# A change to a kernel

A Trainium2 kernel in Tile. Each change is traced through the code before it is run; then its result is given, and at the end why.

## The inputs

From the reference program:

~~~python
D_MODEL = 1024
BATCH = 1
SEQ = 512
DEPTH = 2
GRID_W = 64
CTX_LEN = 256
HEAD_DIM = 64
NORM_EPS = 1e-6
POOL_WIDTH = D_MODEL // 4
POOL_WINDOWS = (2, 4, 8, 16)
POOL_GROUP = POOL_WIDTH // 4
GLA_WIDTH = D_MODEL // 4
GLA_DK = 64
GLA_DV = 64
GLA_HEADS = GLA_WIDTH // GLA_DV
GLA_GATE_RANK = 16
GLA_GATE_NORM = 16.0
GLA_CHUNK = 64
ATTN_WIDTH = D_MODEL // 2
ATTN_Q_HEADS = ATTN_WIDTH // HEAD_DIM
ATTN_KV_HEADS = ATTN_Q_HEADS // 4
ATTN_KV_WIDTH = ATTN_KV_HEADS * HEAD_DIM
Q_BLOCK = 128
ROPE_THETA = 10000.0
MLP_HIDDEN = 4 * D_MODEL
IN_SIZES = (POOL_WIDTH,
            GLA_HEADS * GLA_DK, GLA_HEADS * GLA_DK,
            GLA_WIDTH, GLA_WIDTH,
            GLA_GATE_RANK, GLA_GATE_RANK,
            ATTN_WIDTH, ATTN_KV_WIDTH, ATTN_KV_WIDTH)
IN_WIDTH = sum(IN_SIZES)
MIX_WIDTH = POOL_WIDTH + GLA_WIDTH + ATTN_WIDTH
kernel_name = "hybrid_pool_gla_gqa_prefix_dit"
_drawn_inputs = setup_inputs
def setup_inputs(seed: int = 0) -> dict:
    key = jax.random.key(seed)
    ks = jax.random.split(key, 20)
    D = D_MODEL
    nrm = lambda k, shape, scale: jax.random.normal(k, shape, jnp.float32) * scale
    return {
        "x": nrm(ks[0], (BATCH, SEQ, D), 1.0),
        "c": nrm(ks[1], (BATCH, D), 1.0),
        "ctx": nrm(ks[2], (BATCH, CTX_LEN, D), 1.0),
        "c_ctx": nrm(ks[3], (D,), 1.0),
        "w_mod": nrm(ks[4], (DEPTH, D, 6 * D), 0.5 * D ** -0.5),
        "b_mod": nrm(ks[5], (DEPTH, 6 * D), 0.01),
        "g_mix": 1.0 + nrm(ks[6], (DEPTH, D), 0.05),
        "w_in": nrm(ks[7], (DEPTH, D, IN_WIDTH), D ** -0.5),
        "w_pool": nrm(ks[8], (DEPTH, 4, POOL_GROUP, POOL_GROUP), POOL_GROUP ** -0.5),
        "s_pool": 1.0 + nrm(ks[9], (DEPTH, POOL_WIDTH), 0.1),
        "w_gate": nrm(ks[10], (DEPTH, 2, GLA_GATE_RANK, GLA_HEADS * GLA_DK), GLA_GATE_RANK ** -0.5),
        "b_gate": nrm(ks[11], (DEPTH, 2, GLA_HEADS * GLA_DK), 0.1),
        "g_gla": 1.0 + nrm(ks[12], (DEPTH, GLA_DV), 0.05),
        "g_q": 1.0 + nrm(ks[13], (DEPTH, HEAD_DIM), 0.05),
        "g_k": 1.0 + nrm(ks[14], (DEPTH, HEAD_DIM), 0.05),
        "w_out": nrm(ks[15], (DEPTH, MIX_WIDTH, D), MIX_WIDTH ** -0.5),
        "g_mlp": 1.0 + nrm(ks[16], (DEPTH, D), 0.05),
        "w_up": nrm(ks[17], (DEPTH, D, MLP_HIDDEN), D ** -0.5),
        "w_down": nrm(ks[18], (DEPTH, MLP_HIDDEN, D), MLP_HIDDEN ** -0.5),
        "g_final": 1.0 + nrm(ks[19], (D,), 0.05),
    }
def setup_inputs(seed=0):
    import zlib
    import numpy as np
    out = dict(_drawn_inputs(seed))
    spreads = {}
    factors = {'ctx': 2.845,
     'g_mix': 3.336,
     's_pool': 3.017,
     'b_gate': 8.0,
     'g_gla': 8.0,
     'g_q': 8.0,
     'g_k': 8.0,
     'g_mlp': 3.409}
    for name, (base, spread) in spreads.items():
        noise = np.random.default_rng([zlib.crc32(name.encode()), seed]).standard_normal(out[name].shape)
        drawn = base * np.exp(spread * noise) if base else spread * noise
        out[name] = __import__('jax').numpy.asarray(drawn.astype(out[name].dtype))
    for name, factor in factors.items():
        out[name] = (out[name] * factor).astype(out[name].dtype)
    return out
~~~

## The kernel

This version passes the check below. Parts that the changes do not touch are left out, as marked.

~~~python
from contextlib import ExitStack
import numpy as np
import concourse.bass as bass
import concourse.tile as tile
from concourse import mybir
from concourse.masks import make_identity
from concourse._compat import with_exitstack
F32 = mybir.dt.float32
F32R = mybir.dt.float32r
I32 = mybir.dt.int32
AF = mybir.ActivationFunctionType
ALU = mybir.AluOpType
AX = mybir.AxisListType
D = 1024
NL = 512
NC = 256
NT = NL + NC
KT = 8
HID = 4096
EPS = 1e-6
LEVELS = (64, 32, 16, 8, 4, 2, 1)
C_GV, C_GG, C_R, C_AQ = 768, 1024, 1280, 1312
@with_exitstack
def hybrid_kernel(ctx, tc, x, c, cx, c_ctx, w_mod, b_mod, g_mix, w_in, w_pool, s_pool, w_gate, b_gate,
                  g_gla, g_q, g_k, w_out, g_mlp, w_up, w_down, g_final, k_mask, k_rope, k_edge, k_invw, out):
    nc = tc.nc
    V, A, G, T = nc.vector, nc.scalar, nc.gpsimd, nc.tensor
    const = ctx.enter_context(tc.tile_pool(name="const", bufs=1))
    lay = ctx.enter_context(tc.tile_pool(name="lay", bufs=1))
    wp = ctx.enter_context(tc.tile_pool(name="wp", bufs=5))
    sp = ctx.enter_context(tc.tile_pool(name="sp", bufs=32))
    mp = ctx.enter_context(tc.tile_pool(name="mp", bufs=2))
    dp = ctx.enter_context(tc.tile_pool(name="dp", bufs=1, space=bass.MemoryType.DRAM))
    pa = ctx.enter_context(tc.tile_pool(name="pa", bufs=2, space=bass.MemoryType.PSUM))
    pb = ctx.enter_context(tc.tile_pool(name="pb", bufs=3, space=bass.MemoryType.PSUM))
    pc = ctx.enter_context(tc.tile_pool(name="pc", bufs=1, space=bass.MemoryType.PSUM))
    uid = [0]
    def nm(s):
        uid[0] += 1
        return f"{s}_{uid[0]}"
    def slot(s, dt=F32, w=NT):
        return sp.tile([128, w], dt, tag="S", name=nm(s))
    def psA(s):
        return pa.tile([128, 1024], F32, tag="pa", name=nm(s))
    def psB(s):
        return pb.tile([128, 512], F32, tag="pb", name=nm(s))
    def psC(s):
        return pc.tile([128, 512], F32, tag="pc", name=nm(s))
    def sub_lo(lo, full, hi):
        V.tensor_tensor(lo, full, hi.bitcast(F32), ALU.subtract)
    A.preload_act_table_set("natural_log_exp_and_others")
    crow = slot("crow", w=128)[0:16]
    nc.sync.dma_start(crow[0:8], c[0].rearrange("(a b) -> a b", b=128))
    nc.sync.dma_start(crow[8:16], c_ctx.rearrange("(a b) -> a b", b=128))
    ident = const.tile([128, 128], F32, name="ident")
    make_identity(nc, ident)
    mhalf = const.tile([128, 1], F32, name="mhalf")
# ... lines 58 to 65 stand in the diff
        A.activation(tmp, tmp, AF.Ln, bias=one)
        A.activation(tmp, tmp, AF.Exp, scale=-1.0)
        V.tensor_tensor(dst, src, tmp, ALU.mult)
    sstat = const.tile([128, KT, 32], F32, name="sstat")
    V.memset(sstat, 0.0)
    pcv = psB("pcv")
    T.transpose(pcv[:, 0:16], crow, ident[0:16, 0:16])
    cvec = const.tile([128, 16], F32, name="cvec")
    V.tensor_copy(cvec, pcv[:, 0:16])
    stmp = const.tile([128, 16], F32, name="stmp")
# ... lines 76 to 78 left out
    vec = const.tile([128, 2 * NV], F32, name="vec")
    edge = const.tile([128, 2, 2, 8], F32, name="edge")
    invw = const.tile([128, 2], F32, name="invw")
    def load_params(l):
        prow = slot("prow", w=128)[0:NV]
# ... lines 84 to 87 left out
        pv = psB("pv")
        T.transpose(pv[:, 0:NV], prow, ident[0:NV, 0:NV])
        V.tensor_copy(vec[:, l * NV:(l + 1) * NV], pv[:, 0:NV])
    def wload(src):
        shp = [128] + list(src.shape[1:])
        n = int(np.prod(shp[1:]))
        raw = wp.tile([128, n], F32, tag="raw", name=nm("raw"), bufs=3)
        rv = raw.rearrange("p (a b) -> p a b", b=shp[2])
        nc.sync.dma_start(rv, src)
        hi = wp.tile([128, n], F32R, tag="hi", name=nm("whi"))
        lo = wp.tile([128, n], F32R, tag="lo", name=nm("wlo"))
# ... lines 99 to 107 left out
    def wrows(w, r0):
        hi, lo = wload(w[r0:r0 + 128, :].rearrange("p (a n) -> p a n", a=1))
# ... lines 110 to 112 left out
    def modulation_round(l, r, modT, rp=None, rtag="raw", rbufs=3):
        pm = psC("pm")
        for k in range(KT):
            yield
            for h in range(2):
                raw = (rp or wp).tile([128, 1024], F32, tag=rtag, name=nm("rawm"), bufs=rbufs)
                c0 = r * 2048 + h * 1024
# ... lines 120 to 124 left out
        for j in range(4):
            c0 = r * 2048 + j * 512
            nc.scalar.dma_start(brow[32 * j:32 * j + 32], b_mod[l, c0:c0 + 512].partition_broadcast(32))
        V.tensor_tensor(brow, pm, brow, ALU.add)
        pt = psC("pt")
        for cc in range(4):
            T.transpose(pt[:, cc * 128:(cc + 1) * 128], brow[:, cc * 128:(cc + 1) * 128], ident)
# ... lines 132 to 135 left out
                for jj in range(2):
                    row = 32 * (jj + (2 if r == 2 else 0)) + s
                    nc.scalar.dma_start(gaD[l, which, s:s + 1, jj * 512:(jj + 1) * 512], brow[row:row + 1, :])
    def mod_vec(modT, idx, s):
        r, j0 = idx // 2, (idx % 2) * 2
        return modT[:, r, j0:j0 + 2, :, s]
    def load_ga(l, which, s):
        t = bp.tile([128, D], F32, tag="ga", name=nm("ga"), bufs=2)
        nc.scalar.dma_start(t, gaD[l, which, s].partition_broadcast(128))
        return t
# ... lines 146 to 155 stand in the diff
        ss = mp.tile([128, 1], F32, tag="ss", name=nm("ss"))
        A.activation(xn, xt, AF.Square, accum_out=ss)
        return xn, rstd_of(ss, D, "rstd")
    def norm_transpose(tiles, getx, hT, sc, sh):
        for t0 in range(0, len(tiles), 2):
            pair = tiles[t0:t0 + 2]
            s = 0 if pair[0] < 4 else 1
            xns = []
            for t in pair:
                xt = getx(t)
                xn, r = norm_rows(xt)
                V.tensor_scalar(xn, xt, r, None, ALU.mult)
                xns.append(xn)
            col = pair[0] * 128
            for k2 in range(0, KT, 2):
                ps = psB("ptr")
                for kk in range(2):
                    for i, xn in enumerate(xns):
                        T.transpose(ps[:, kk * 256 + i * 128:kk * 256 + (i + 1) * 128],
                                    xn[:, (k2 + kk) * 128:(k2 + kk + 1) * 128], ident)
                full = bp.tile([128, 512], F32, tag="full", name=nm("full"), bufs=2)
                for kk in range(2):
# ... lines 178 to 181 left out
                    hi, lo = hT[k]
                    A.activation(hi[:, col:col + 256], f, AF.Copy)
                    (V if kk else G).tensor_tensor(lo[:, col:col + 256], f, hi[:, col:col + 256].bitcast(F32), ALU.subtract)
    def new_hT(s):
        return [(slot(s + "h", F32R), slot(s + "l", F32R)) for _ in range(KT)]
    def passes(wh, wl, hh, hl):
        return ((wh, hh), (wh, hl), (wl, hh))
    def fm_matmul(ps, wk, hT, nk, lat, ctxs):
        for k in range(nk):
            wh, wl = wk(k)
            hh, hl = hT[k]
            for i, (a, b) in enumerate(passes(wh, wl, hh, hl)):
                st, sp_ = (k == 0 and i == 0), (k == nk - 1 and i == 2)
                if lat:
                    T.matmul(ps[:, 0:NL], a, b[:, 0:NL], start=st, stop=sp_)
                if ctxs:
                    T.matmul(ps[:, NL:NT], a, b[:, NL:NT], start=st, stop=sp_)
    def tm_matmul(ps, t, wk, hT, nk, c0=0, n=None):
        for k in range(nk):
            wh, wl = wk(k)
            hh, hl = hT[k]
            sl = slice(t * 128, (t + 1) * 128)
            for i, (a, b) in enumerate(((hh, wh), (hl, wh), (hh, wl))):
                bb = b if n is None else b[:, c0:c0 + n]
# ... lines 206 to 216 stand in the diff
        o = l * NV
        L["spoolT"], L["bgT"] = vec[:, o + 16:o + 18], vec[:, o + 18:o + 22]
        wg = ta.tile([32, 2, 256], F32, tag="wg", name=nm("wg"))
        G.memset(wg, 0.0)
        for d in range(2):
            nc.scalar.dma_start(wg[16 * d:16 * d + 16, d, :], w_gate[l, d])
        wpl = lay.tile([128, 2, 128], F32, tag="wpl", name=nm("wpl"))
        G.memset(wpl, 0.0)
        for g in range(4):
            hh = 64 * (g % 2)
            nc.scalar.dma_start(wpl[hh:hh + 64, g // 2, hh:hh + 64], w_pool[l, g])
        gr = ta.tile([128, 3, 64], F32, tag="gr", name=nm("gr"))
# ... lines 229 to 231 left out
        rq = ta.tile([128, 2, 4, 64], F32, name=nm("rq"))
        for i, dst in ((1, rq), (2, rk)):
            g_ = gr[:, i]
            G.tensor_tensor(dst[:, 0], rk[:, 0], g_.unsqueeze(1).to_broadcast([128, 4, 64]), ALU.mult)
# ... lines 236 to 241 left out
        L.update(mask=mask, wg=wg, wpl=wpl, gr=gr, rq=rq, rk=rk)
# ... lines 243 to 255 left out
    def run(g):
        for _ in g:
            pass
    def merge(main, other, ratio):
        acc = 0.0
        for _ in main:
# ... lines 262 to 274 left out
    MODS = [None, None]
    for l in range(2):
        both = l == 0
# ... lines 278 to 285 left out
        if l == 0:
            xstack = ExitStack()
            bp = xstack.enter_context(tc.tile_pool(name="np", bufs=1))
# ... lines 289 to 294 left out
            for t0 in range(0, 6, 2):
# ... lines 296 to 301 left out
                for k2 in range(0, KT, 2):
# ... lines 303 to 307 left out
                    for kk in range(2):
                        dst = xT[k2 + kk][:, t0 * 128:t0 * 128 + 256]
# ... lines 310 to 317 left out
            for s, c0, c1 in ((0, 0, NL), (1, NL, NT)):
                for k in range(KT):
                    hi, lo = hT[k]
                    f = xT[k]
                    sc_, sh_ = scT[:, 0, s, k:k + 1], shT[:, 0, s, k:k + 1]
# ... lines 323 to 335 left out
        mods = mod_rest(0, MODS[0]) if both else iter(())
        tstack = ExitStack()
        LT = layer_tables(l, tstack.enter_context(tc.tile_pool(name=f"ta{l}", bufs=1)))
        spoolT, bgT, wg, wpl, gr, rq, rk, mask = (
# ... lines 340 to 342 left out
        gp = gstack.enter_context(tc.tile_pool(name=f"gp{l}", bufs=1))
        GU = gp.tile([128, 6, 544], F32, tag="GU", name=nm("GU"))
        def gslot(s, tag, dt=F32, bufs=1, w=NT):
            return gp.tile([128, w], dt, tag=tag, name=nm(s), bufs=bufs)
# ... lines 347 to 356 left out
        gq, gk = [None, None], [None, None]
        for pr in range(2):
            for qk in range(2):
# ... lines 360 to 363 left out
                dst = slot("gk" if isk else "gq")
# ... lines 365 to 372 left out
        rT = gp.tile([32, NT], F32, tag="gt", name=nm("rT"), bufs=6)
        ps = psA("rT")
# ... lines 375 to 387 left out
        def gla_thread():
            ncl = 6 if both else 4
            NA = ncl * 128
            BS = []
            scanm = gslot("scanm", "gt", bufs=6, w=NT + 1)
            G.memset(scanm, 1.0)
            G.memset(scanm[:, 0:NT + 1:128], 0.0)
            for pr in range(2):
                bs = []
                for d in range(2):
                    yield
                    ps = psA("z")
                    lw = wg[:, d, pr * 128:(pr + 1) * 128]
                    T.matmul(ps[:, 0:NL], lw, rT[:, 0:NL], start=True, stop=True)
                    T.matmul(ps[:, NL:NT], lw, rT[:, NL:NT], start=True, stop=True)
                    z = gslot("z", "gt", bufs=6)
                    e = gslot("e", "gt", bufs=6)
                    A.activation(z, ps[:, 0:NT], AF.Identity, bias=bgT[:, 2 * d + pr:2 * d + pr + 1])
                    V.scalar_tensor_tensor(e, z, -1.0, z, ALU.mult, ALU.max)
                    A.activation(e, e, AF.Exp, scale=-1.0)
                    A.activation(e, e, AF.Ln, bias=one)
                    V.scalar_tensor_tensor(z, z, 0.0, e, ALU.min, ALU.subtract)
                    b_ = slot("b")
                    if d == 0:
                        V.tensor_tensor_scan(b_, scanm[:, 0:NT], z, 0.0, ALU.mult, ALU.add)
                    else:
# ... lines 414 to 427 stand in the diff
                    ebl = mp.tile([128, 6], F32, tag="ebl", name=nm("ebl"))
                    A.activation(ebl.unsqueeze(2), bl, AF.Exp, scale=1.0 / 16)
                    kb = gslot("kb", "gt", bufs=6)
                    kb3 = kb.rearrange("p (c i) -> p c i", i=128)
# ... lines 432 to 460 stand in the diff
                        s = LEVELS[li]
                        n = NA // (2 * s)
                        xq = gslot("xq", "gt", bufs=6) if pr == 0 else slot("xq")
                        bF4 = bF[:, 0:NA].rearrange("p (n u s) -> p n u s", u=2, s=s)
                        bB4 = bB[:, 0:NA].rearrange("p (n u s) -> p n u s", u=2, s=s)
                        xq4 = xq[:, 0:NA].rearrange("p (n u s) -> p n u s", u=2, s=s)
                        refF = bF4[:, :, 0, s - 1:s].to_broadcast([128, n, s])
                        refB = bB4[:, :, 1, 0:1].to_broadcast([128, n, s])
                        G.tensor_tensor(xq4[:, :, 1], bF4[:, :, 1], refF, ALU.subtract)
                        G.tensor_tensor(xq4[:, :, 0], bB4[:, :, 0], refB, ALU.subtract)
                        A.activation(xq[:, 0:NA], xq[:, 0:NA], AF.Exp, scale=1.0 / 16)
                        V.tensor_tensor(xq[:, 0:NA], xq[:, 0:NA], q_[:, 0:NA], ALU.mult)
                        if s > 1:
                            xk = gslot("xk", "gt", bufs=6) if pr == 0 else slot("xk")
                            xk4 = xk[:, 0:NA].rearrange("p (n u s) -> p n u s", u=2, s=s)
                            G.tensor_tensor(xk4[:, :, 0], refF, bF4[:, :, 0], ALU.subtract)
                            G.tensor_tensor(xk4[:, :, 1], refB, bB4[:, :, 1], ALU.subtract)
                            A.activation(xk[:, 0:NA], xk[:, 0:NA], AF.Exp, scale=1.0 / 16)
                            V.tensor_tensor(xk[:, 0:NA], xk[:, 0:NA], k_[:, 0:NA], ALU.mult)
                        else:
# ... lines 481 to 504 stand in the diff
                    A.activation(t_[:, 0:NA], bs[d][:, 0:NA], AF.Exp, scale=1.0 / 16)
                    V.tensor_tensor(t_[:, 0:NA], t_[:, 0:NA], q_[:, 0:NA], ALU.mult)
                    qe.append(t_)
                ot = gslot("o", "gt", bufs=6) if pr == 0 else slot("o")
                for c0, cn in ((0, 4), (4, 2)):
                    if c0 >= ncl:
                        continue
                    ps = psA("o")
                    for ci in range(cn):
                        cc = c0 + ci
# ... lines 515 to 524 stand in the diff
                    ov = ot[:, c0 * 128:(c0 + cn) * 128]
                    pv_ = ps.rearrange("p (h c e) -> p c h e", h=2, e=64)[:, 0:cn]
                    ov4 = ov.rearrange("p (c h e) -> p c h e", h=2, e=64)
                    A.activation(ov4, pv_, AF.Square)
                    ss = mp.tile([128, m], F32, tag="ssg", name=nm("ssg"))
                    V.tensor_reduce(ss, ov.rearrange("p (m e) -> p m e", e=64), AX.X, ALU.add)
                    r = rstd_of(ss, 64, "rsg")
                    V.tensor_tensor(ov4, pv_, r.rearrange("p (c h) -> p c h", h=2).unsqueeze(3).to_broadcast([128, cn, 2, 64]), ALU.mult)
# ... lines 533 to 538 stand in the diff
        pmt = []
        def qview(t, hp):
            c0 = (t % 3) * 256 + (hp % 2) * 128
            return Uq[hp // 2][t // 3][:, c0:c0 + 128]
        def vview(t, kv):
            c0 = (t % 3) * 256 + kv * 128
            return Uv[t // 3][:, c0:c0 + 128]
        def rope_mult(v, tab, tmp, nt, nh):
            for half in range(2):
                for z in range(2):
                    d0 = half * 32 + z * 16
                    s0 = half * 32 + (1 - z) * 16
                    G.tensor_tensor(tmp[:, :, :, d0:d0 + 16], v[:, :, :, s0:s0 + 16],
                                    tab[:, 1, :, d0:d0 + 16].unsqueeze(2).to_broadcast([128, nt, nh, 16]), ALU.mult)
            V.tensor_tensor(v, v, tab[:, 0].unsqueeze(2).to_broadcast([128, nt, nh, 64]), ALU.mult)
            V.tensor_tensor(v, v, tmp, ALU.add)
        def head_norm(v, sq, nh, post=None):
            A.activation(sq, v, AF.Square)
            ss = mp.tile([128, nh], F32, tag="ssa", name=nm("ssa"))
            V.tensor_reduce(ss, sq, AX.X, ALU.add)
            r = rstd_of(ss, 64, "rsa", post)
            V.tensor_tensor(v, v, r.unsqueeze(2).to_broadcast([128, nh, 64]), ALU.mult)
        def a_thread():
# ... lines 562 to 583 left out
            for cb in range(2):
                wk = wcols(W, C_AQ + cb * 256, 256, 2)
                for t in live:
# ... lines 587 to 594 left out
                    if t % 3 == 2 or t == live[-1]:
                        nt = t % 3 + 1
# ... lines 597 to 609 left out
            for bp_ in range(2):
# ... lines 611 to 622 left out
                else:
                    V.tensor_tensor(sb[:, 2:790], sa[:, 1:789], sa[:, 3:791], ALU.add)
                    V.tensor_tensor(sa[:, 4:788], sb[:, 2:786], sb[:, 6:790], ALU.add)
                    V.tensor_tensor(sb[64:128, 8:784], sa[64:128, 4:780], sa[64:128, 12:788], ALU.add)
                for rows, s_ in ((slice(0, 64), sa), (slice(64, 128), sb)):
                    for c0, cn, d0 in (((8, NL, 0), (528, NC, NL)) if both else ((8, NL, 0),)):
                        G.tensor_tensor(s_[rows, c0:c0 + 8], s_[rows, c0:c0 + 8], edge[rows, bp_, 0], ALU.mult)
                        G.tensor_tensor(s_[rows, c0 + cn - 8:c0 + cn], s_[rows, c0 + cn - 8:c0 + cn], edge[rows, bp_, 1], ALU.mult)
                        V.scalar_tensor_tensor(m_[rows, d0:d0 + cn], s_[rows, c0:c0 + cn], invw[rows, bp_:bp_ + 1],
                                               pt[rows, c0:c0 + cn], ALU.mult, ALU.subtract)
                pmt.append(m_)
                yield
        mixT = [None] * KT
        def mix_new(k):
            mixT[k] = (slot("mixh", F32R), slot("mixl", F32R))
            return mixT[k]
        def pool_thread():
            for bp_ in range(2):
                m_ = pmt[bp_]
                hi, lo = mix_new(bp_)
                ps = psA("pool")
                T.matmul(ps[:, 0:NL], wpl[:, bp_], m_[:, 0:NL], start=True, stop=True)
                if both:
                    T.matmul(ps[:, NL:NT], wpl[:, bp_], m_[:, NL:NT], start=True, stop=True)
                V.tensor_scalar(m_[:, 0:N_], ps[:, 0:N_], spoolT[:, bp_:bp_ + 1], None, ALU.mult)
                A.activation(hi[:, 0:N_], m_[:, 0:N_], AF.Copy)
# ... lines 649 to 654 stand in the diff
                T.transpose(ps[:, t * 128:(t + 1) * 128], UKt[0][:, t * 128:(t + 1) * 128], ident)
            for kv in range(2):
                kh, kl = slot("kh", F32R), slot("kl", F32R)
                src = ps[64 * kv:64 * kv + 64, 0:NT]
                A.activation(kh[0:64], src, AF.Copy)
                sub_lo(kl[0:64], src, kh[0:64])
# ... lines 661 to 666 stand in the diff
            for s in range(2 if both else 1):
# ... lines 668 to 674 stand in the diff
                    for i, t in enumerate(tiles):
                        lq = qs[:, t * 128:(t + 1) * 128]
                        sv = sc_[:, i * NC:(i + 1) * NC]
                        T.matmul(sv, lq, kh[:, NL:NT], start=True, stop=False)
# ... lines 679 to 687 stand in the diff
                for t in tiles:
                    lq = qs[:, t * 128:(t + 1) * 128]
                    sc_ = psA("sc")
                    for z0, zn in ((0, NL), (NL, NC)):
# ... lines 692 to 704 stand in the diff
            for s in range(2 if both else 1):
                pts, sm = P[s]
                nt = len(pts)
                kts = list(range(6)) if s == 0 else [4, 5]
                nq = nt * 128
                av_ = psC("av")
                for ki, kt in enumerate(kts):
# ... lines 712 to 719 stand in the diff
                    T.matmul(av_[:, 0:nq], vst, ph[:, 0:nq], start=(ki == 0), stop=False)
# ... lines 721 to 742 stand in the diff
        def q_stack(hp):
            mix_new(4 + hp)
            pq = [psB("qT"), psB("qT")] if both else [psB("qT")]
            for t in live:
                T.transpose(pq[t // 4][:, (t % 4) * 128:(t % 4 + 1) * 128], qview(t, hp), ident)
            for hh in range(2):
                qs = slot("qs", F32R)
                for i, pq_ in enumerate(pq):
                    n0, n1 = (0, NL) if i == 0 else (NL, NT)
                    src = pq_[64 * hh:64 * hh + 64, 0:n1 - n0]
# ... lines 753 to 773 stand in the diff
            for t in live:
# ... lines 775 to 803 stand in the diff
        for p2 in range(len(live) // 2):
            XP[p2] = bp.tile([128, 2, D], F32, tag=f"X{p2}", name=nm("X"))
            t0 = 2 * p2 * 128
            src = xD[t0:t0 + 256] if l else (x[0, t0:t0 + 256] if p2 < 2 else cx[0])
            nc.scalar.dma_start(XP[p2], src.rearrange("(t p) d -> p t d", p=128))
            X[2 * p2], X[2 * p2 + 1] = XP[p2][:, 0], XP[p2][:, 1]
        ga = [load_ga(l, 0, s) for s in range(2 if both else 1)]
        for cb in range(4):
            wk = wcols(w_out[l], cb * 256, 256, 2)
            sl = slice(cb * 256, (cb + 1) * 256)
            pa_ = [psA("op"), psA("op")] if cb % 2 else None
            for p2 in range(len(live) // 2):
                ps = pa_[p2 // 2][:, (p2 % 2) * 512:(p2 % 2) * 512 + 512] if cb % 2 else psB("op")
# ... lines 817 to 820 left out
                V.tensor_tensor(t3, ps.rearrange("p (t d) -> p t d", t=2),
                                ga[0 if p2 < 2 else 1][:, sl].unsqueeze(1).to_broadcast([128, 2, 256]), ALU.mult)
                G.tensor_tensor(XP[p2][:, :, sl], XP[p2][:, :, sl], t3, ALU.add)
        h2 = new_hT("h2")
        norm_transpose(live, lambda t: X[t], h2, [scT[:, 1, s] for s in range(2)], [shT[:, 1, s] for s in range(2)])
        ga = [load_ga(l, 1, s) for s in range(2 if both else 1)]
# ... lines 827 to 838 left out
        mods = iter(())
        if both:
            MODS[1] = mod_tiles(1)
            mods = mod_all(1, MODS[1])
        for b in range(NB):
            act = []
            for i in range(4):
                wk = wcols(w_up[l], b * 512 + i * 128, 128, 1)
                ps = psA("up")
                fm_matmul(ps, wk, h2, KT, True, both)
                r_ = slot("relu")
                A.activation(r_[:, 0:N_], ps[:, 0:N_], AF.Relu)
                ah, al = slot("ah", F32R), slot("al", F32R)
                V.tensor_tensor(r_[:, 0:N_], r_[:, 0:N_], r_[:, 0:N_], ALU.mult)
                A.activation(ah[:, 0:N_], r_[:, 0:N_], AF.Copy)
                sub_lo(al[:, 0:N_], r_[:, 0:N_], ah[:, 0:N_])
                act.append((ah, al))
                next(mods, None)
            if pend is not None:
                down(*pend)
            pend = (act, b)
        run(mods)
        down(*pend)
    gf = bp.tile([128, D], F32, tag="ga", name="gf", bufs=2)
    nc.scalar.dma_start(gf, g_final.partition_broadcast(128))
    for t in range(4):
        xn, r = norm_rows(X[t])
        V.scalar_tensor_tensor(xn, X[t], r, gf, ALU.mult, ALU.mult)
        nc.sync.dma_start(out[0, t * 128:(t + 1) * 128], xn)
# ... lines 868 to 877 stand in the diff
    rope = np.zeros((2, NL, 64), f)
    for half, pos in enumerate((tok // 64, tok % 64)):
        ang = (pos.astype(f)[:, None] * inv).astype(f)
        cs, sn = np.cos(ang).astype(f), np.sin(ang).astype(f)
        o = half * 32
        rope[0, :, o:o + 16] = cs
        rope[0, :, o + 16:o + 32] = cs
        rope[1, :, o:o + 16] = -sn
        rope[1, :, o + 16:o + 32] = sn
    rope = np.ascontiguousarray(rope.reshape(2, 4, 128, 64).transpose(2, 0, 1, 3))
    edge = np.ones((128, 2, 2, 8), f)
    invw = np.zeros((128, 2), f)
    for g, w in enumerate((2, 4, 8, 16)):
        rows = slice(64 * (g % 2), 64 * (g % 2) + 64)
        invw[rows, g // 2] = 1.0 / w
        n = 64
        t = np.arange(n)
# ... lines 895 to 901 stand in the diff
    import concourse.bacc as _bacc
    from concourse.bass_utils import run_bass_kernel_spmd as _run
    nc = _bacc.Bacc("TRN2", target_bir_lowering=False, num_devices=1)
    host = {n: np.ascontiguousarray(inputs[n]) for n in _INS}
    host.update(_constants())
    arrays, args = {}, []
    for name, a in host.items():
# ... lines 909 to 915 stand in the diff
~~~

## The check

Each version is built for the chip and then run in the instruction-level simulator with its race detector on. The run must end, and the outputs must be finite and agree with the reference within bounds. A version can fail by a data race, a semaphore race, a deadlock, NaN or inf, wrong values, a read of memory that it has not written, or a refusal by the build. The simulator fills memory that was never written with NaN and refuses most reads of bytes that still belong to an earlier tile. Tile gives a tile its slot at its first write; tiles of one tag take their slots in the order in which the code first writes them, while other ready work may be reordered; a deadlock over slots is found when the kernel is built. The race detector takes semaphore waits and drains, with what follows from them, as order. Queue order serves between TensorE's matmuls and transposes, except in the row-tile case below; on another engine it does not order a compute instruction's write after an earlier compute instruction's read, whatever the distance. It also counts as data races, when nothing orders them, two engines on one PSUM bank and 32-partition quadrant, reads included; two matmuls from different row tiles of one tiling mode into one bank and quadrant; and two Pool instructions in which different Q7 cores both read or both write the same 16 partitions, the cores being counted from each operand's start partition. A wait on an engine's compute instruction covers its earlier compute instructions. Most reads of SBUF or PSUM bytes last written under another tensor's name are refused, padding included.

## Change 1, to the kernel above

~~~diff
--- before.py
+++ after.py
@@ -58,8 +58,8 @@
     V.memset(mhalf, -0.5)
     one = const.tile([128, 1], F32, name="one")
     V.memset(one, 1.0)
-    zero = const.tile([128, 1], F32, name="zero")
-    V.memset(zero, 0.0)
+    epsc = const.tile([128, 1], F32, name="epsc")
+    V.memset(epsc, EPS)
     def silu(dst, src, tmp):
         V.tensor_scalar(tmp, src, -87.0, None, ALU.max)
         A.activation(tmp, tmp, AF.Exp, scale=-1.0)
@@ -146,10 +146,19 @@
     def rstd_of(ss, n, tag, post=None):
         w = ss.shape[1]
         r = mp.tile([128, w], F32, tag=tag, name=nm(tag))
-        G.tensor_scalar(r, ss, 1.0 / n, EPS, ALU.mult, ALU.add)
-        G.tensor_tensor(r, r, mhalf.to_broadcast([128, w]), ALU.pow)
+        if w == 1:
+            G.tensor_scalar(r, ss, 1.0 / n, EPS, ALU.mult, ALU.add)
+            G.tensor_tensor(r, r, mhalf, ALU.pow)
+            return r
+        u = mp.tile([128, w], F32, tag=tag + "u", name=nm(tag))
+        A.activation(r, ss, AF.Ln, scale=1.0 / n, bias=epsc)
+        A.activation(r, r, AF.Exp, scale=-0.5)
+        V.tensor_scalar(ss, ss, 1.0 / n, EPS, ALU.mult, ALU.add)
+        V.scalar_tensor_tensor(u, r, -0.5, ss, ALU.mult, ALU.mult)
+        V.tensor_tensor(u, u, r, ALU.mult)
+        V.scalar_tensor_tensor(r, u, 1.5, r, ALU.add, ALU.mult)
         if post is not None:
-            G.tensor_scalar(r, r, post, None, ALU.mult)
+            V.tensor_scalar(r, r, post, None, ALU.mult)
         return r
     def norm_rows(xt, tag="xn"):
         xn = bp.tile([128, D], F32, tag=tag, name=nm(tag), bufs=2)
@@ -206,11 +215,8 @@
                 T.matmul(ps, a[:, sl], bb, start=(k == 0 and i == 0), stop=(k == nk - 1 and i == 2))
     def layer_tables(l, ta):
         L = {}
-        mask = ta.tile([128, 7, 128], mybir.dt.uint8, name=nm("mask"))
-        mraw = slot("mraw", I32)
-        nc.scalar.dma_start(mraw, k_mask)
-        G.tensor_copy(mask[:, 0:6], mraw.rearrange("p (n i) -> p n i", i=128))
-        G.tensor_copy(mask[:, 6], ident)
+        mask = ta.tile([128, 5, 32], I32, name=nm("mask"))
+        nc.scalar.dma_start(mask, k_mask)
         rk = ta.tile([128, 2, 4, 64], F32, name=nm("rk"))
         nc.scalar.dma_start(rk, k_rope)
         L["gmixT"], L["gmlpT"] = vec[:, l * NV:l * NV + 8], vec[:, l * NV + 8:l * NV + 16]
@@ -414,14 +420,13 @@
                         V.tensor_tensor_scan(b_[:, ::-1], scanm[:, 1:NT + 1][:, ::-1], z[:, ::-1], 0.0, ALU.mult, ALU.add)
                     bs.append(b_)
                 BS.append(bs)
-            for pr in range(2):
-                q_, k_ = gq[pr], gk[pr]
-                bs = BS[pr]
-                bF, bB = bs
-                S0 = {}
+            S0 = [{}, {}]
+            ATS = [None, None]
+            def states(pr):
+                k_ = gk[pr]
                 for d in range(2):
                     yield
-                    b_ = bs[d]
+                    b_ = BS[pr][d]
                     b3 = b_.rearrange("p (c i) -> p c i", i=128)
                     edgec = 127 if d == 0 else 0
                     bl = b3[:, :, edgec:edgec + 1]
@@ -432,29 +437,35 @@
                     V.tensor_tensor(kb3, bl.to_broadcast([128, 6, 128]), b3, ALU.subtract)
                     A.activation(kb, kb, AF.Exp, scale=1.0 / 16)
                     V.tensor_tensor(kb, kb, k_, ALU.mult)
-                    kbT = slot("kbT") if pr else gslot("kbT", "kbT")
+                    kbT = slot("kbT")
                     ps = psA("kbt")
                     for t in range(6):
                         T.transpose(ps[:, t * 128:(t + 1) * 128], kb[:, t * 128:(t + 1) * 128], ident)
                     A.activation(kbT, ps[:, 0:NT], AF.Copy)
                     order = [4, 5, 0, 1, 2, 3] if d == 0 else [5, 4, 3, 2, 1, 0]
-                    st = gp.tile([128, 5, 64], F32, tag="st", name=nm("st"), bufs=2)
-                    ps = psA("inc")
-                    for i in range(5):
-                        cc = order[i]
-                        T.matmul(ps[:, i * 128:(i + 1) * 128], kbT[:, cc * 128:(cc + 1) * 128],
-                                 GU[:, cc, pr * 128:(pr + 1) * 128], start=True, stop=True)
+                    st = gp.tile([128, 5, 64], F32, tag="st", name=nm("st"), bufs=3)
+                    ps = psB("inc")
                     for i in range(5):
                         cc = order[i]
                         for hh in range(2):
-                            rows = slice(64 * hh, 64 * hh + 64)
-                            inc = ps[rows, i * 128 + 64 * hh:i * 128 + 64 * hh + 64]
-                            if i == 0:
-                                V.tensor_copy(st[rows, 0], inc)
-                            else:
-                                V.scalar_tensor_tensor(st[rows, i], st[rows, i - 1], ebl[rows, cc:cc + 1], inc, ALU.mult, ALU.add)
-                        S0[(d, order[i + 1])] = st[:, i]
-                AT = gp.tile([128, 2, NA // 128, 128], F32, tag="AT", name=nm("AT"))
+                            T.matmul(ps[64 * hh:64 * hh + 64, i * 64:(i + 1) * 64],
+                                     kbT[:, cc * 128 + 64 * hh:cc * 128 + 64 * hh + 64],
+                                     GU[:, cc, pr * 128 + 64 * hh:pr * 128 + 64 * hh + 64], start=True, stop=True)
+                    for i in range(5):
+                        cc = order[i]
+                        inc = ps[:, i * 64:(i + 1) * 64]
+                        if i == 0:
+                            V.tensor_copy(st[:, 0], inc)
+                        else:
+                            V.scalar_tensor_tensor(st[:, i], st[:, i - 1], ebl[:, cc:cc + 1], inc, ALU.mult, ALU.add)
+                        S0[pr][(d, order[i + 1])] = st[:, i]
+            def levels(pr):
+                q_, k_ = gq[pr], gk[pr]
+                bF, bB = BS[pr]
+                at = gp.tile([128, 2, ncl, 128], F32, tag="AT", name=nm("AT"))
+                AT = [at[:, 0], at[:, 1]]
+                ATS[pr] = AT
+                dg = gp.tile([128, 2, ncl, 32], F32, tag="dg", name=nm("dg"))
                 for li in range(8):
                     yield
                     if li < 7:
@@ -481,24 +492,35 @@
                             xk = k_
                     else:
                         xq, xk = q_, k_
-                    for c0, cn in ((0, 4), (4, 2)):
-                        if c0 >= ncl:
-                            continue
-                        ps = psA("att")
-                        for ci in range(cn):
-                            cs = slice((c0 + ci) * 128, (c0 + ci + 1) * 128)
+                    bw = 64 if li == 0 else 32
+                    nb = 128 // bw
+                    ps = psA("att") if bw * 2 * ncl > 512 else psB("att")
+                    for c in range(ncl):
+                        for g in range(nb):
+                            j0 = c * 128 + g * bw
+                            i0 = c * 128 + ((g ^ 1) if li < 2 else g) * bw
                             for hh in range(2):
                                 rows = slice(64 * hh, 64 * hh + 64)
-                                T.matmul(ps[:, hh * 512 + ci * 128:hh * 512 + (ci + 1) * 128], xk[rows, cs], xq[rows, cs],
+                                o0 = (hh * ncl + c) * bw
+                                T.matmul(ps[g * bw:(g + 1) * bw, o0:o0 + bw], xk[rows, j0:j0 + bw], xq[rows, i0:i0 + bw],
                                          start=True, stop=True)
-                        dst = AT[:, :, c0:c0 + cn]
-                        src = ps.rearrange("p (h c i) -> p h c i", h=2, c=4)[:, :, 0:cn]
-                        if li == 0:
-                            V.tensor_copy(dst, src)
-                        else:
+                    pv_ = ps[:, 0:2 * ncl * bw].rearrange("p (h c i) -> p h c i", h=2, i=bw)
+                    if li < 2:
+                        for g in range(nb):
                             for hh in range(2):
-                                V.copy_predicated(dst[:, hh], mask[:, li - 1].unsqueeze(1).to_broadcast([128, cn, 128]), src[:, hh])
+                                A.activation(AT[hh][g * bw:(g + 1) * bw, :, (g ^ 1) * bw:((g ^ 1) + 1) * bw],
+                                             pv_[g * bw:(g + 1) * bw, hh], AF.Copy)
+                    elif li == 2:
+                        V.tensor_copy(dg, pv_)
+                    else:
+                        mk = mask[:, li - 3].unsqueeze(1).to_broadcast([128, 2 * ncl, 32])
+                        V.copy_predicated(dg.rearrange("p h c i -> p (h c) i"), mk, pv_.rearrange("p h c i -> p (h c) i"))
+                for g in range(4):
+                    for hh in range(2):
+                        A.activation(AT[hh][32 * g:32 * g + 32, :, 32 * g:32 * g + 32], dg[32 * g:32 * g + 32, hh], AF.Copy)
+            def outputs(pr):
                 yield
+                q_, bs, AT = gq[pr], BS[pr], ATS[pr]
                 qe = []
                 for d in range(2):
                     t_ = gslot("qe", "gt", bufs=6) if pr == 0 else slot("qe")
@@ -515,10 +537,10 @@
                         for hh in range(2):
                             rows = slice(64 * hh, 64 * hh + 64)
                             po = ps[:, hh * 512 + ci * 64:hh * 512 + ci * 64 + 64]
-                            terms = [(AT[:, hh, cc], GU[:, cc, pr * 128 + hh * 64:pr * 128 + hh * 64 + 64])]
+                            terms = [(AT[hh][:, cc], GU[:, cc, pr * 128 + hh * 64:pr * 128 + hh * 64 + 64])]
                             for d in range(2):
-                                if (d, cc) in S0:
-                                    terms.append((qe[d][rows, cc * 128:(cc + 1) * 128], S0[(d, cc)][rows]))
+                                if (d, cc) in S0[pr]:
+                                    terms.append((qe[d][rows, cc * 128:(cc + 1) * 128], S0[pr][(d, cc)][rows]))
                             for i, (a, b) in enumerate(terms):
                                 T.matmul(po, a, b, start=(i == 0), stop=(i == len(terms) - 1))
                     m = cn * 2
@@ -533,6 +555,12 @@
                     ovc = ov.rearrange("p (c e) -> p c e", e=128)
                     gs = GU[:, c0:c0 + cn, 256 + pr * 128:256 + pr * 128 + 128]
                     V.tensor_tensor(gs, gs, ovc, ALU.mult)
+            yield from states(0)
+            yield from levels(0)
+            yield from states(1)
+            yield from outputs(0)
+            yield from levels(1)
+            yield from outputs(1)
         Uq = [[None, None], [None, None]]
         Uv = [None, None]
         UKt = []
@@ -649,6 +677,7 @@
                 G.tensor_tensor(lo[:, 0:N_], m_[:, 0:N_], hi[:, 0:N_].bitcast(F32), ALU.subtract)
                 yield
         kst = []
+        SM, FP = [None, None], [None, None]
         def k_stack():
             ps = psA("kT")
             for t in alltiles:
@@ -661,6 +690,10 @@
                 V.tensor_copy(kh[64:128], kh[0:64].bitcast(F32))
                 V.tensor_copy(kl[64:128], kl[0:64].bitcast(F32))
                 kst.append((kh, kl))
+        def ptile(h, t):
+            if h % 2 == 1 and t < 3:
+                return wp.tile([128, 1024], F32, tag="raw", name=nm("p"), bufs=3)[:, 0:NT]
+            return gslot("p", "gt", bufs=6)
         def softmax_part(h, qs, P):
             kv = h // 4
             kh, kl = kst[kv]
@@ -668,7 +701,10 @@
                 tiles = lat_tiles if s == 0 else [4, 5]
                 kc0, kn = (0, NT) if s == 0 else (NL, NC)
                 pts = []
-                sm = mp.tile([128, 4], F32, tag="sm", name=nm("sm"), bufs=4)
+                hh = h % 2
+                if hh == 0:
+                    SM[s] = mp.tile([128, 4, 2], F32, tag="sm", name=nm("sm"), bufs=4)
+                sm = SM[s]
                 P.append((pts, sm))
                 if s == 1:
                     sc_ = psA("scc")
@@ -679,9 +715,10 @@
                         T.matmul(sv, lq, kl[:, NL:NT], start=False, stop=True)
                     nmx = mp.tile([128, 2], F32, tag="nmx", name=nm("nmx"), bufs=4)
                     V.tensor_reduce(nmx, sc_[:, 0:2 * NC].rearrange("p (t k) -> p t k", t=2), AX.X, ALU.max, negate=True)
+                    pcx = slot("pcx", w=2 * NC)
                     for i in range(2):
-                        p_ = slot("pcx", w=NC) if h == 0 else ap_.tile([128, NC], F32, tag="pcx", name=nm("pcx"), bufs=4)
-                        A.activation(p_, sc_[:, i * NC:(i + 1) * NC], AF.Exp, bias=nmx[:, i:i + 1], accum_out=sm[:, i:i + 1])
+                        p_ = pcx[:, i * NC:(i + 1) * NC]
+                        A.activation(p_, sc_[:, i * NC:(i + 1) * NC], AF.Exp, bias=nmx[:, i:i + 1], accum_out=sm[:, i, hh:hh + 1])
                         pts.append(p_)
                     tiles = []
                     yield
@@ -692,13 +729,13 @@
                         T.matmul(sc_[:, z0:z0 + zn], lq, kh[:, z0:z0 + zn], start=True, stop=False)
                         T.matmul(sc_[:, z0:z0 + zn], lq, kl[:, z0:z0 + zn], start=False, stop=True)
                     sv = sc_[:, 0:NT]
-                    p_ = slot("p") if h % 2 == 0 else ap_.tile([128, NT], F32, tag="p", name=nm("p"), bufs=4)
+                    p_ = ptile(h, t)
                     nmx = mp.tile([128, 1], F32, tag="nmx", name=nm("nmx"), bufs=4)
                     V.tensor_reduce(nmx, sv, AX.X, ALU.max, negate=True)
-                    A.activation(p_, sv, AF.Exp, bias=nmx, accum_out=sm[:, len(pts):len(pts) + 1])
+                    A.activation(p_, sv, AF.Exp, bias=nmx, accum_out=sm[:, len(pts), hh:hh + 1])
                     pts.append(p_)
                     yield
-                V.reciprocal(sm[:, 0:len(pts)], sm[:, 0:len(pts)])
+                V.reciprocal(sm[:, 0:len(pts), hh], sm[:, 0:len(pts), hh])
         def value_part(h, P):
             kv, hh = h // 4, h % 2
             mhi, mlo = mixT[4 + h // 2]
@@ -712,8 +749,8 @@
                     pt_ = psB("pT")
                     for i, p_ in enumerate(pts):
                         T.transpose(pt_[:, i * 128:(i + 1) * 128], p_[:, ki * 128:(ki + 1) * 128], ident)
-                    ph = ap_.tile([128, 512], F32R, tag="ph", name=nm("ph"), bufs=4)
-                    pl = ap_.tile([128, 512], F32R, tag="pl", name=nm("pl"), bufs=4)
+                    ph = wp.tile([128, 1024], F32R, tag="hi", name=nm("ph"))
+                    pl = wp.tile([128, 1024], F32R, tag="lo", name=nm("pl"))
                     A.activation(ph[:, 0:nq], pt_[:, 0:nq], AF.Copy)
                     sub_lo(pl[:, 0:nq], pt_[:, 0:nq], ph[:, 0:nq])
                     vst = vview(kt, kv)
@@ -721,22 +758,24 @@
                     T.matmul(av_[:, 0:nq], vst, pl[:, 0:nq], start=False, stop=(ki == len(kts) - 1))
                     if ki < len(kts) - 1:
                         yield
-                rb_ = psB("rb")
-                for i in range(nt):
-                    T.matmul(rb_[0:64, i * 128:(i + 1) * 128], sm[:, i:i + 1].to_broadcast([128, 64]), ident,
-                             start=True, stop=True)
-                q0 = 0 if s == 0 else NL
-                rows = slice(64 * hh, 64 * hh + 64)
-                other = slice(64 - 64 * hh, 128 - 64 * hh)
-                fc = ap_.tile([128, 512], F32, tag="fc", name=nm("fc"), bufs=2)
-                rb = ap_.tile([128, 512], F32, tag="rb", name=nm("rb"), bufs=2)[rows, 0:nq]
-                f, c2 = fc[rows, 0:nq], fc[other, 0:nq]
+                if hh == 0:
+                    FP[s] = slot("fp", w=nq)
+                f, rows = FP[s], slice(64 * hh, 64 * hh + 64)
+                c2 = slot("c2", w=nq)[rows]
                 A.activation(c2, av_[64:128, 0:nq], AF.Copy)
-                A.activation(rb, rb_[0:64, 0:nq], AF.Copy)
-                V.tensor_tensor(f, av_[0:64, 0:nq], c2, ALU.add)
-                G.tensor_tensor(f, f, rb, ALU.mult)
-                A.activation(mhi[rows, q0:q0 + nq], f, AF.Copy)
-                G.tensor_tensor(mlo[rows, q0:q0 + nq], f, mhi[rows, q0:q0 + nq].bitcast(F32), ALU.subtract)
+                V.tensor_tensor(f[rows], av_[0:64, 0:nq], c2, ALU.add)
+                if hh == 1:
+                    rb_ = psB("rb")
+                    for i in range(nt):
+                        for h2_ in range(2):
+                            T.matmul(rb_[64 * h2_:64 * h2_ + 64, i * 128:(i + 1) * 128],
+                                     sm[:, i, h2_:h2_ + 1].to_broadcast([128, 64]), ident, start=True, stop=True)
+                    q0 = 0 if s == 0 else NL
+                    rb = slot("rb", w=nq)
+                    A.activation(rb, rb_[:, 0:nq], AF.Copy)
+                    G.tensor_tensor(f, f, rb, ALU.mult)
+                    A.activation(mhi[:, q0:q0 + nq], f, AF.Copy)
+                    G.tensor_tensor(mlo[:, q0:q0 + nq], f, mhi[:, q0:q0 + nq].bitcast(F32), ALU.subtract)
                 yield
         pool_ = pool_thread()
         qst = {}
@@ -753,21 +792,45 @@
                     A.activation(qs[0:64, n0:n1], src, AF.Copy)
                     sub_lo(qs[64:128, n0:n1], src, qs[0:64, n0:n1])
                 qst[hp * 2 + hh] = qs
-        def att_start(P):
+        def att_thread():
             k_stack()
             yield
             q_stack(0)
             yield
-            yield from softmax_part(0, qst[0], P)
-        PV = []
-        at_, pre_ = a_thread(), att_start(PV)
+            PV = []
+            yield from softmax_part(0, qst[0], PV)
+            n_s, n_v = (5, 8) if both else (4, 6)
+            for h in range(1, 8):
+                if h % 2 == 0:
+                    q_stack(h // 2)
+                P = []
+                vp = value_part(h - 1, PV)
+                done = 0
+                for i, _ in enumerate(softmax_part(h, qst[h], P)):
+                    want = (i + 1) * n_v // n_s
+                    while done < want:
+                        next(vp, None)
+                        done += 1
+                    yield
+                run(vp)
+                PV = P
+                next(pool_, None)
+                yield
+            yield from value_part(7, PV)
+            run(pool_)
+        at_, att_ = a_thread(), att_thread()
         for i, _ in enumerate(gla_thread()):
-            next(at_, None)
-            if i % 3 == 2:
+            for _ in range(1):
+                next(at_, None)
+            if i >= 22:
+                run(at_)
+                run(mods)
+                for _ in range(2):
+                    next(att_, None)
+            if i % 1 == 1 - 1:
                 next(mods, None)
         run(at_)
         run(mods)
-        run(pre_)
         for pr in range(2):
             hi, lo = mix_new(2 + pr)
             ps = psA("ot")
@@ -775,29 +838,9 @@
                 T.transpose(ps[:, t * 128:(t + 1) * 128], GU[:, t, 256 + pr * 128:384 + pr * 128], ident)
             A.activation(hi[:, 0:N_], ps[:, 0:N_], AF.Copy)
             sub_lo(lo[:, 0:N_], ps[:, 0:N_], hi[:, 0:N_])
+        run(att_)
         gstack.close()
         tstack.close()
-        astack = ExitStack()
-        ap_ = astack.enter_context(tc.tile_pool(name=f"at{l}", bufs=1))
-        for h in range(1, 8):
-            if h % 2 == 1 and h < 7:
-                q_stack(h // 2 + 1)
-            P = []
-            vp = value_part(h - 1, PV)
-            sp_ = softmax_part(h, qst[h], P)
-            n_s, n_v = (5, 8) if both else (4, 6)
-            done = 0
-            for i, _ in enumerate(sp_):
-                want = (i + 1) * n_v // n_s
-                while done < want:
-                    next(vp, None)
-                    done += 1
-            run(vp)
-            PV = P
-            next(pool_, None)
-        run(value_part(7, PV))
-        run(pool_)
-        astack.close()
         xstack = ExitStack()
         bp = xstack.enter_context(tc.tile_pool(name=f"bp{l}", bufs=1))
         X, XP = {}, {}
@@ -868,10 +911,11 @@
     xstack.close()
 def _constants():
     j = np.arange(128)[:, None]
-    i = np.arange(128)[None, :]
-    mask = np.zeros((128, 6, 128), np.int32)
-    for n, s in enumerate(LEVELS[1:]):
+    i = 32 * (j // 32) + np.arange(32)[None, :]
+    mask = np.zeros((128, 5, 32), np.int32)
+    for n, s in enumerate(LEVELS[3:]):
         mask[:, n] = (j // (2 * s) == i // (2 * s)) & (j // s != i // s)
+    mask[:, 4] = j == i
     f = np.float32
     inv = np.power(f(10000.0), -np.arange(0, 32, 2, dtype=f) / f(32.0)).astype(f)
     tok = np.arange(NL)
@@ -895,7 +939,7 @@
         cnt = np.clip(t + w // 2 - 1, 0, n - 1) - np.clip(t - w // 2, 0, n - 1) + 1
         edge[rows, g // 2, 0] = (w / cnt[:8]).astype(f)
         edge[rows, g // 2, 1] = (w / cnt[-8:]).astype(f)
-    return {"k_mask": mask.reshape(128, 768), "k_rope": rope, "k_edge": edge, "k_invw": invw}
+    return {"k_mask": mask, "k_rope": rope, "k_edge": edge, "k_invw": invw}
 _INS = ["x", "c", "ctx", "c_ctx", "w_mod", "b_mod", "g_mix", "w_in", "w_pool", "s_pool", "w_gate", "b_gate",
         "g_gla", "g_q", "g_k", "w_out", "g_mlp", "w_up", "w_down", "g_final"]
 def kernel(**inputs):
@@ -909,7 +953,7 @@
         arrays[f"in_{name}_dram"] = a
         args.append(nc.dram_tensor(f"in_{name}_dram", a.shape, mybir.dt.from_np(a.dtype), kind="ExternalInput").ap())
     args.append(nc.dram_tensor("out_dram", (1, NL, D), F32, kind="ExternalOutput").ap())
-    with tile.TileContext(nc) as tc:
+    with tile.TileContext(nc, schedule_with_timeline_sim=True) as tc:
         hybrid_kernel(tc, *args)
     r = _run(nc, [arrays], core_ids=[0])
     return r.results[0]["out_dram"]
~~~

### Trace

1. Hunks in order.
- `zero` becomes `epsc`, const pool, [128,1].
- `rstd_of`: w==1 stays on GpSimd; wider goes to Ln, Exp and a Newton step; new tag `tag+"u"` in `mp`; `ss` is overwritten.
- `mask` becomes I32 [128,5,32], loaded by one DMA.
- The GLA loop splits into `states`, `levels`, `outputs`; `S0` per pr.
- `states`: `kbT` from `slot`, `st` bufs 3, `inc` in `psB`, matmuls per 64-partition half; `levels` adds `at` (tag AT) and `dg`.
- `levels`: blocks of width `bw`, output column `o0`, `psA` or `psB`, copies into `AT` and `dg`.
- `outputs` indexes `AT[hh]`, `S0[pr]`.
- Call order: states(0), levels(0), states(1), outputs(0), levels(1), outputs(1).
- `SM`, `FP`, `ptile` (tags raw, gt), `sm` [128,4,2], `pcx` in a slot.
- `value_part`: `ph`/`pl` in `wp` tags hi/lo, `c2` on `rows`, scaling once per head pair.
- `att_thread` interleaved from GLA trip 22; pool `at{l}` removed.
- Constants: mask for `LEVELS[3:]` plus the diagonal; `schedule_with_timeline_sim=True`.

2. `rstd_of`. With v = ss/n + EPS, Ln then Exp(scale -0.5) gives r ≈ v^-0.5. Then u = -0.5·r·v, u = u·r, r = (u+1.5)·r, which is the Newton step. Ln and Exp sit in the preloaded set. Is `post` lost at w==1? The printed w==1 caller is `rstd_of(ss, D, "rstd")`, with no `post`. No printed line reads `ss` after the call or uses `zero`; left-out lines cannot be checked.

3. Mask. `LEVELS[3:]` = (8,4,2,1) fills indices 0..3, index 4 is the diagonal. `mask[:, li - 3]` for li=3..7 reads 0..4, and li=3 has s = LEVELS[3] = 8. Level 2 (s=16) is the unmasked base in `dg`, later levels overwrite inner blocks. Indices agree; the DMA is I32 to I32, no cast.

4. `states` matmuls. `kbT[:, ...]` and `GU[:, cc, ...]` span all 128 partitions, so K=128 and one row tile. Outputs are partitions 0:64 and 64:128, columns i·64 up to 320 of 512: two column tiles on disjoint quadrants. Each matmul is start and stop, nothing accumulates. `st[:, i]` takes one PSUM input, and its SBUF operands start at partition 0. Clean.

5. Can `st` deadlock with 3 slots? states(0) takes two, states(1) d=0 the third, states(1) d=1 needs one of the first two, released by the matmuls in outputs(0). Those need `ATS[0]`, `qe` and a `psA("o")` slot. States(1) d=1 holds `psA("kbt")` until the `kbT` copy, which does not wait on `st`. Its `psB("inc")` is held, but outputs(0) prints no `psB`. `qe` needs two of six gt slots; `kb` is released after its transposes. Trips: four yields in the scan loop (0–3), states(0) 4–5, levels(0) 6–13, states(1) 14–15, outputs(0) 16, so attention at trip 22 comes later in priority. No cycle shows; it relies on later-traced work running past a waiting tile.

6. Is every byte of `at` written? li=0 (bw=64, nb=2): rows g·64, columns (g^1)·64, both off-diagonal 64-blocks. li=1 (bw=32, nb=4): pairs (0,1), (1,0), (2,3), (3,2). The final loop writes the four diagonal 32-blocks from `dg`. That is 8+4+4 = 16 blocks of 32×32, all covered before `AT[hh][:, cc]` is read. `dg` is fully written at li=2 before `copy_predicated`.

7. Banks in `levels`, layer 0, ncl=6. The line is `o0 = (hh * ncl + c) * bw`, and a bank holds 512 fp32.
- li=0: 64·2·6 = 768 > 512, `psA`. hh=0 covers columns 0..383, bank 0. hh=1 starts at (6+c)·64: c=0 gives 384, c=1 gives 448, both bank 0; c=2 gives 512 up to c=5 at 704, bank 1.
- li=1..7: 32·12 = 384, `psB`, a single bank. hh=0 covers 0..191, hh=1 covers 192..383.
- Layer 1, ncl=4: li=0 gives 512, not above 512, so `psB` again, one bank.

8. Row tiles. The operands are `xk[rows, ...]` and `xq[rows, ...]` with `rows = slice(64 * hh, 64 * hh + 64)`: K=64, starting at SBUF partition 0 for hh=0 and 64 for hh=1. The Trainium skill, "TensorE: Matmul & The Clock Gate", states that the row position follows the operands' start partition and that matmuls in distinct row groups run concurrently. So hh selects the row tile. The output partitions `ps[g * bw:(g + 1) * bw, ...]` do not depend on hh.

9. First trip: pr=0, li=0, c=0, g=0. hh=0 writes partitions 0..63, columns 0..63, row tile 0. The next instruction, hh=1, writes partitions 0..63, columns 384..447, row tile 64. Both are K=64, M=64, the same tiling mode, bank 0, quadrants 0 and 1. Middle trip li=3, c=2, g=1: columns 64 and 256, partitions 32..63, one bank. Last trip li=7, c=5, g=3: columns 160 and 352, quadrant 3, one bank. Does anything order the pair? They are two TensorE writes to disjoint columns of one tile, with no other engine's instruction between them, so only queue order remains, and queue order does not serve across row tiles. The Trainium skill, "PSUM — Partial Sum Buffer", states that different row tiles cannot use one bank at once and that software must synchronise them. The removed line used `hh * 512 + ci * 128`, which put each row tile in its own bank; that separation is gone. This is a bank conflict on any schedule.

10. `outputs` keeps `hh * 512`, one bank per hh; its K=128 term is a different tiling mode from the K=64 terms. No new pair arises there.

11. `value_part`. `c2 = slot(...)[rows]` is written on the same partitions it is read from; `V.tensor_tensor(f[rows], av_[0:64], c2)` has one PSUM and one SBUF input. `FP[s]` gets rows 0:64 at the even head and 64:128 at the odd head, before `G.tensor_tensor(f, f, rb)`. `sm[:, i, 0:2]` is written by both heads before the `rb_` matmuls, which have K=128 and differ in column tile only. GpSimd operands are SBUF, all from partition 0.

12. Slots in attention. Even heads take four gt tiles, odd heads three raw and one gt: five of six live, while levels(1) and outputs(1) use `slot`. Raw (3) is shared with `wload`; `run(at_)` and `run(mods)` trace those first. `sm` has four slots for two live per pair. The count for tag S (32) cannot be formed, since lines 347–387 and 562–622 are left out; the same holds for the SBUF total, where `dg` adds 1536 B and `mask` shrinks.

13. Weighing. A slot deadlock or space refusal at build would come first but is not shown by the printed lines. The conflict of step 9 follows from printed indices alone and is met at the first two matmuls of levels(0) in layer 0, before `att_thread` starts. The forecast is a data race between row tiles on one PSUM bank and quadrant.

Verdict before the run: it fails with a data race (chance of passing: 5 in 100).

### Result

The version failed with a data race.

~~~text
PsumBankConflict: PSUM bank conflict (core 0): PE WRITE(att_219_1464) and the earlier PE WRITE(att_219_1464) both use PSUM bank 2, partitions 0-31, and nothing orders them: the earlier instruction is PE instruction #786 and engine PE is only synchronized with PE instructions through #785. PSUM collision: two Tensor Engine matmuls from different row tiles (stationary operands at SBUF partitions 0 and 64, tiling mode 64x64) write the same PSUM bank quadrant (partitions 0-63 and 0-63) without ordering. The PE array runs different row tiles of one tiling mode concurrently; on trn2 this is NRT error 1004 (PSUM_COLLISION) at 4 or more fp32 columns per matmul and silently wrong sums at 1-2 columns.
Prior Instruction I-1465 :  PE Matmult wait:S[DVE_49]>=113 out=[dt.float32@att_219_1464_set:[[1024, 64], [1, 64]]] in=[dt.float32@xq_217_1454_set+64:[[768, 64], [1, 64]], dt.float32@xk_218_1459_set:[[768, 64], [1, 64]]] start_tensor_calc=True stop_tensor_calc=True tile_size=(64, 64) tile_position=(0, 0) 
Current Instruction I-1466 :  PE Matmult out=[dt.float32@att_219_1464_set+384:[[1024, 64], [1, 64]]] in=[dt.float32@xq_217_1454_set+49216:[[768, 64], [1, 64]], dt.float32@xk_218_1459_set+49152:[[768, 64], [1, 64]]] start_tensor_calc=True stop_tensor_calc=True tile_size=(64, 64) tile_position=(64, 0) 
~~~

## Trying a fix

Step 9 found it. I-1465 and I-1466 are its first pair: `att_219_1464`, offsets 0 and +384, tile positions (0, 0) and (64, 0), PSUM bank 2. `o0` must give each `hh` its own bank at every level, and the reads must follow.

~~~diff
--- before.py
+++ after.py
@@ -495,5 +495,5 @@
                     bw = 64 if li == 0 else 32
                     nb = 128 // bw
-                    ps = psA("att") if bw * 2 * ncl > 512 else psB("att")
+                    ps = psA("att")
                     for c in range(ncl):
                         for g in range(nb):
@@ -502,8 +502,8 @@
                             for hh in range(2):
                                 rows = slice(64 * hh, 64 * hh + 64)
-                                o0 = (hh * ncl + c) * bw
+                                o0 = hh * 512 + c * bw
                                 T.matmul(ps[g * bw:(g + 1) * bw, o0:o0 + bw], xk[rows, j0:j0 + bw], xq[rows, i0:i0 + bw],
                                          start=True, stop=True)
-                    pv_ = ps[:, 0:2 * ncl * bw].rearrange("p (h c i) -> p h c i", h=2, i=bw)
+                    pv_ = ps.rearrange("p (h c i) -> p h c i", h=2, i=bw)[:, :, 0:ncl]
                     if li < 2:
                         for g in range(nb):
@@ -514,6 +514,7 @@
                         V.tensor_copy(dg, pv_)
                     else:
-                        mk = mask[:, li - 3].unsqueeze(1).to_broadcast([128, 2 * ncl, 32])
-                        V.copy_predicated(dg.rearrange("p h c i -> p (h c) i"), mk, pv_.rearrange("p h c i -> p (h c) i"))
+                        mk = mask[:, li - 3].unsqueeze(1).to_broadcast([128, ncl, 32])
+                        for hh in range(2):
+                            V.copy_predicated(dg[:, hh], mk, pv_[:, hh])
                 for g in range(4):
                     for hh in range(2):
~~~

Each `hh` now fills at most 384 columns of its own 512-column bank, in both layers. The views read only written columns, and the predicated copies go per `hh` because the halves are no longer contiguous. PSUM stays at 4 + 3 + 1 = 8 banks. Levels 1 to 7 now compete for two `pa` slots, but each holder needs no later `pa` tile. The unformed S count or a hidden attention fault remains the main risk. Chance of passing: 77 in 100.

The patched version passed the check.

The pass confirms that a bank per `hh` removes the reported conflict and that no further fault shows in the simulator; the patched version was not run on a chip. It cures the fault and adds no wait between row tiles. It gives up the packing into one `pb` bank at levels 1 to 7, and also at level 0 of layer 1, which the forecast leaves out, and doubles the predicated copies. `outputs` already separates `hh`.

## Why change 1 failed

The rule is in the message and in the Trainium skill, "PSUM — Partial Sum Buffer", which agree: different row tiles of one tiling mode must not write one bank and quadrant unsynchronised. The original kernel also issued both row tiles back to back; `hh * 512 + ci * 128` gave each its own bank. A chip would be harmed too: the page reports error 1004 from 4 fp32 columns per matmul, and these write 64.

The trace in hindsight. Step 9 decided it, from the columns of step 7 and the row tiles of step 8; these hold. The conflicts counted for li=1..7 and layer 1 were not shown by a run, as the message gives only the first pair. The trace named no second fault. Steps 2 and 12 rested on left-out lines, and step 5 on later-traced work running past a waiting `st` tile, which the check's text allows for ready work but the printed lines do not show. The failing version built and ran, and the patched version, which keeps the slot counts but takes every `att` tile from `pa`, built and passed. That settles the deadlock and space doubts for the build and the simulator.

To carry over. When a change repacks the PSUM output columns of matmuls whose operands start at different SBUF partitions, divide each fp32 output column, counted from the start of a bank, by 512. Check that two row tiles of one tiling mode that write the same 32-partition quadrant land in different banks, unless a semaphore wait or an explicit drain orders them. Disjoint columns within one bank do not separate them.
